# A change to a kernel

A Trainium2 kernel in Tile. Each change is traced through the code before it is run; then its result is given, and at the end why.

## The inputs

From the reference program:

~~~python
D_MODEL = 1024
BATCH = 1
SEQ = 512
DEPTH = 2
A_GROUPS = 8
A_GROUP_DIM = 64
A_WIDTH = A_GROUPS * A_GROUP_DIM
A_CHUNK = 128
B_HEADS = 8
B_HEAD_DIM = 64
B_WIDTH = B_HEADS * B_HEAD_DIM
B_BRANCHES = ((128, 1), (512, 4), (2048, 16))
B_BLOCK = 128
C_HEADS = 4
C_DK = 128
C_DV = 256
C_GATE_RANK = 16
C_TAU = 16.0
C_CHUNK = 64
D_FF = 2816
CONV_W = 3
EPS = 1e-6
NEG = -1e30
N_EVEN = (DEPTH + 1) // 2
N_ODD = DEPTH // 2
EVEN_IN = 2 * A_WIDTH + 3 * B_WIDTH
ODD_IN = 2 * C_HEADS * C_DK + 2 * C_HEADS * C_DV + C_GATE_RANK
N_HEADS_ATTN = 8
HEAD_DIM = 64
N_KV_GROUPS = 2
HEADS_PER_GROUP = N_HEADS_ATTN // N_KV_GROUPS
D_ATTN = N_HEADS_ATTN * HEAD_DIM
D_KV = N_KV_GROUPS * HEAD_DIM
D_CONV = D_MODEL - D_ATTN
CONV_WIDTH = 3
CMP_BLOCK = 32
CMP_STRIDE = 16
CMP_OVERLAP = CMP_BLOCK // CMP_STRIDE
CMP_HIDDEN = 256
SEL_BLOCK = 64
SEL_RATIO = SEL_BLOCK // CMP_STRIDE
N_SELECT = 16
WINDOW = 512
Q_BLOCK = 128
ROPE_THETA = 500000.0
ROPE_DIM = HEAD_DIM // 4
NEG_INF = -1e30
def setup_inputs(seed=0):
    out = dict(first_inputs(seed))
    for name, value in second_inputs(seed + 1).items():
        if name != "x":
            out[name + "_2"] = value
    return out
def setup_inputs(seed=0):
    import zlib
    import numpy as np
    out = dict(_drawn_inputs(seed))
    spreads = {}
    factors = {'ev_a_ln_b': 8.0,
     'ev_q_g': 5.195,
     'ev_k_g': 4.489,
     'ffn_conv_b': 4.357,
     'cmp_pe_k_2': 8.0,
     'cmp_pe_v_2': 2.941,
     'ffn2_norm_post_2': 2.714}
    for name, (base, spread) in spreads.items():
        noise = np.random.default_rng([zlib.crc32(name.encode()), seed]).standard_normal(out[name].shape)
        drawn = base * np.exp(spread * noise) if base else spread * noise
        out[name] = __import__('jax').numpy.asarray(drawn.astype(out[name].dtype))
    for name, factor in factors.items():
        out[name] = (out[name] * factor).astype(out[name].dtype)
    return out
~~~

## The kernel

This version passes the check below. Parts that the changes do not touch are left out, as marked.

~~~python
from contextlib import ExitStack
import heapq
import math
import concourse.bass as bass
import concourse.tile as tile
from concourse import mybir
F32 = mybir.dt.float32
F32R = mybir.dt.float32r
I32 = mybir.dt.int32
AF = mybir.ActivationFunctionType
ALU = mybir.AluOpType
AX = mybir.AxisListType
S = 512
D = 1024
NT = 4
KB = 8
FF = 2816
FB = 22
EPS = 1e-6
def rows(ap, n):
    return bass.AP(tensor=ap.tensor, offset=ap.offset, ap=[[0, 128], [1, n]])
HALF = [slice(0, 512), slice(512, 1024)]
def tok(t):
    return slice(t * 128, t * 128 + 128)
class Core:
    def __init__(self, ctx, tc):
        self.tc, self.nc = tc, tc.nc
        pool = lambda name, **k: ctx.enter_context(tc.tile_pool(name=name, **k))
        self.const = pool("const", bufs=1)
        self.res = pool("res", bufs=1)
        self.arena = pool("arena", bufs=1)
        self.wraw = pool("wraw", bufs=2)
        self.wsp = pool("wsp", bufs=11)
        self.tmp = pool("tmp", bufs=2)
        self.tiny = pool("tiny", bufs=3)
        self.diag = pool("diag", bufs=3)
        self.psum = pool("psum", bufs=8, space=bass.MemoryType.PSUM)
        self.mhalf = self.const.tile([128, 1], F32, name="mhalf")
        self.nc.vector.memset(self.mhalf, -0.5)
        self.x = [self.res.tile([128, D], F32, name=f"x{t}") for t in range(NT)]
        self.clk, self.seq, self.queue, self.inside = 0.0, 0, [], False
    def after(self, us, fn, tag=None):
        self.seq += 1
        heapq.heappush(self.queue, (self.clk + us, self.seq, tag, fn))
    def pop(self):
        fn = heapq.heappop(self.queue)[3]
        was, self.inside = self.inside, True
        fn()
        self.inside = was
    def tick(self):
        while not self.inside and self.queue and self.queue[0][0] <= self.clk:
            self.pop()
    def ensure(self, tag):
        while any(e[2] == tag for e in self.queue):
            self.pop()
    def flush(self):
        while self.queue:
            self.pop()
    def mm(self, out, a, b, start, stop, us=None, loose=False):
        r = self.nc.tensor.matmul(out, a, b, start=start, stop=stop, skip_group_check=loose)
        n = 1
        for d in b.shape[1:]:
            n *= d
        self.clk += us if us is not None else max(n, 128) * 0.42e-3
        self.tick()
        return r
    def tr(self, out, src):
        self.clk += 0.213
        self.nc.tensor.transpose(out, src, self.ident)
        self.tick()
    def mm3(self, out, a, b, start, stop):
        self.mm(out, a[0], b[0], start, False)
        self.mm(out, a[0], b[1], False, False)
        return self.mm(out, a[1], b[0], False, stop)
    def bank(self, shape=(128, 512)):
        return self.psum.tile(list(shape), F32, name="ps")
    def big(self, shape, dtype=F32, name="big"):
        return self.arena.tile(list(shape), dtype, name=name, tag="big", bufs=4)
    def mid(self, shape, dtype=F32, name="mid"):
        return self.arena.tile(list(shape), dtype, name=name, tag="mid", bufs=7)
    def small(self, n, name="sm"):
        return self.arena.tile([128, n], F32, name=name, tag="sm", bufs=1)
    def load(self, ap, shape):
        raw = self.wraw.tile(list(shape), F32, name="raw")
        self.nc.sync.dma_start(raw, ap)
        return raw
    def split_to(self, hi, lo, src):
        self.nc.scalar.copy(hi, src)
        self.nc.vector.tensor_sub(lo, src, hi.bitcast(F32))
    def piece(self, src):
        hi = self.wsp.tile(list(src.shape), F32R, name="wh")
        lo = self.wsp.tile(list(src.shape), F32R, name="wl")
        self.split_to(hi, lo, src)
        return hi, lo
    def rstd(self, ss, n, w, k=1.0):
        nc = self.nc
        r = self.tiny.tile([128, w], F32, name="rstd")
        nc.vector.tensor_scalar(r, ss, 1.0 / (n * k * k), EPS / (k * k), op0=ALU.mult, op1=ALU.add)
        nc.gpsimd.tensor_tensor(r, r, self.mhalf.to_broadcast([128, w]), op=ALU.pow)
        return r
    def new_xt(self):
        self.xh = self.big([128, KB, S], F32R, "xth")
        self.xl = self.big([128, KB, S], F32R, "xtl")
    def put_x(self, t, b, ps):
        dst = (slice(None), slice(4 * b, 4 * b + 4), tok(t))
        self.split_to(self.xh[dst], self.xl[dst], ps)
    def inv(self, ss, eps):
        nc = self.nc
        m = self.tiny.tile([128, 1], F32, name="rstd")
        nc.vector.tensor_scalar(m, ss[:, 0:1], ss[:, 1:2], eps, op0=ALU.add, op1=ALU.add)
        nc.gpsimd.tensor_tensor(m, m, self.mhalf, op=ALU.pow)
        return m
    def norm_in(self, t, g, wait, put, acc=None):
        nc = self.nc
        x = self.x[t]
        acc = acc or [self.bank() for _ in range(2)]
        xp = self.tmp.tile([128, D], F32, name="xn")
        ss = self.tiny.tile([128, 2], F32, name="ss2")
# ... lines 119 to 123 left out
        dg = self.diag.tile([128, 128], F32, name="dg")
        self.normed = nc.vector.tensor_scalar(dg, self.ident, r, None, op0=ALU.mult).ins
        def pe():
            for b in range(2):
                ps = self.bank((128, 4, 128))
                for j in range(4):
                    self.mm(ps[:, j], xp[:, tok(4 * b + j)], dg, True, True, us=0.213)
                put(t, b, ps)
        self.after(wait, pe, ("xt", t))
    def new_forms(self):
        self.sums = []
        self.raw4 = self.big([128, 4, 4, 256], F32, "raw4")
        self.forms = {}
        for n in ("11", "12", "22", "s1", "s2", "s3", "s4"):
            f = self.mid([128, 2, 4, 256], F32R, "f" + n)
            self.forms[n] = f[:, 0], f[:, 1]
    def put_forms(self, t, b, ps):
# ... lines 141 to 143 left out
        def form(n, src):
            self.split_to(self.forms[n][0][:, :, c], self.forms[n][1][:, :, c], src)
# ... lines 146 to 151 left out
        else:
            a21 = self.a21
            form("22", ps)
            def sums():
                nc.vector.tensor_add(q[2], ps, q[2])
                form("s1", q[2])
                nc.vector.tensor_sub(q[3], q[2], q[0])
                form("s2", q[3])
                nc.vector.tensor_sub(q[0], q[0], a21)
                form("s3", q[0])
                nc.gpsimd.tensor_sub(q[1], q[1], q[3])
                form("s4", q[1])
            self.sums.append(sums)
    def need_x(self, *ts):
        for t in ts:
            self.ensure(("xt", t))
    def outproj(self, wd, n, part, late, finish, order=None):
        acc = [[self.bank() for _ in range(2)] for _ in range(NT)]
        hs, ws, raw = [], [], None
        def step(t, k):
            for b in range(2):
                self.mm3(acc[t][b], (hs[k][0][:, tok(t)], hs[k][1][:, tok(t)]), ws[k][b], k == 0, k == n - 1)
        for k in range(n):
            f = order[k] if order else k
            if k % 2 == 0:
                raw = self.load(wd[f * 128:f * 128 + 256].rearrange("(k p) c -> p k c", p=128), (128, 2, D))
            ws.append([self.piece(raw[:, k % 2, HALF[b]]) for b in range(2)])
            hs.append(part(f))
            if k < n - late:
                for t in range(NT):
                    step(t, k)
        finish.start()
        for t in range(NT):
            for k in range(n - late, n):
                step(t, k)
            finish(t, acc[t])
    def proj_tok(self, w, c0, n, evac, tok_outer=False):
        ws = []
        for q in range(2):
            raw = self.load(w[q * 512:q * 512 + 512, c0:c0 + n].rearrange("(k p) c -> p k c", p=128), (128, 4, n))
            ws += [self.piece(raw[:, r]) for r in range(4)]
        def step(ps, t, k):
            self.mm3(ps[:, :n], (self.xh[:, k, tok(t)], self.xl[:, k, tok(t)]), ws[k], k == 0, k == KB - 1)
        if tok_outer:
            for t in range(NT):
                self.need_x(t)
                ps = self.bank()
                for k in range(KB):
                    step(ps, t, k)
                    yield
                evac(t, ps)
        else:
            self.need_x(*range(NT))
            ps = [self.bank() for _ in range(NT)]
            for k in range(KB):
                for t in range(NT):
                    step(ps[t], t, k)
                    yield
            for t in range(NT):
                evac(t, ps[t])
    def proj_feat(self, w, c0, n, evac):
        self.need_x(*range(NT))
        raw = self.load(w[:, c0:c0 + n].rearrange("(k p) c -> p k c", p=128), (128, KB, n))
        w2 = [self.piece(raw[:, 4 * q:4 * q + 4]) for q in range(2)]
        ps = self.bank()
        for k in range(KB):
            self.mm3(ps[:n], [w[:, k % 4] for w in w2[k // 4]], (self.xh[:, k], self.xl[:, k]), k == 0, k == KB - 1)
            yield
        evac(ps)
    def ffn(self, wg, wu, wd, finish, conv=None, late=4):
        nc, tc = self.nc, self.tc
        h3 = [self.big([128, 8, S], F32, f"h{j}") for j in range(3)]
        gr = self.big([128, 4, 2, S], F32, "gr")
        if conv is not None:
            cw = self.small(4 * FB).rearrange("p (j f) -> p j f", j=4)
            nc.sync.dma_start(cw, conv)
        X = self.forms
        def hp(p):
            return h3[p // 4][:, 2 * (p % 4):2 * (p % 4) + 2]
        def weights(w, p):
            raw = self.load(w[:, p * 256:p * 256 + 256].rearrange("(k p) c -> p k c", p=128), (128, KB, 256))
# ... lines 233 to 238 left out
            nc.gpsimd.tensor_sub(b21, b11, b21)
            def rest():
                for i, src in ((6, b11), (7, b12), (3, b22)):
                    r[i] = self.piece(src)
            return r, b21, rest
        def prod(bank, c0, form, w, start):
            f = X[form]
            out = bank[:, c0:c0 + 256]
            for k in range(4):
                a, b = (w[0][:, k], w[1][:, k]), (f[0][:, k], f[1][:, k])
                self.mm(out, a[0], b[0], start and k == 0, False, loose=True)
                self.mm(out, a[0], b[1], False, False, loose=True)
                self.mm(out, a[1], b[0], False, k == 3, loose=True)
        todo = [(w, n, p) for p in range(FB // 2) for n, w in ((0, wg), (1, wu))]
        live, ahead = {}, 2
        def quad(d, j, e):
            return d[:, j].rearrange("p (a e c) -> p a e c", a=2, e=2)[:, :, e]
        def half(bank, e):
            return bank[:, 256 * e:256 * e + 256].rearrange("p (a c) -> p a c", a=2)
        def first(m):
            w, n, p = todo[m]
            r, b21, rest = weights(w, p)
            s = live[m] = Unit(w=r, b21=b21, rest=rest, a=self.bank(), c=self.bank())
            s.d = hp(p) if n else gr[:, p % 4]
            s.q = [[quad(s.d, j, e) for j in range(2)] for e in range(2)]
            prod(s.a, 0, "11", r[1], True)
            nc.scalar.copy(s.q[0][0], half(s.a, 0))
            prod(s.c, 0, "12", r[2], True)
            nc.vector.tensor_add(s.q[0][0], half(s.c, 0), s.q[0][0])
        def second(m):
            s = live[m]
            s.w[4] = self.piece(s.b21)
            prod(s.c, 256, "22", s.w[4], True)
        def middle(m):
            s = live[m]
            s.rest()
            s.b = self.bank()
            prod(s.b, 0, "s1", s.w[5], True)
# ... lines 277 to 284 left out
        def last(m):
# ... lines 286 to 294 left out
            else:
                c = self.tmp.tile([128, 2, S], F32, name="xn")
                for j in range(2):
                    f = 2 * p + j
                    nc.scalar.activation(c[:, j], g[:, j], AF.Identity, bias=cw[:, 3, f:f + 1], scale=cw[:, 2, f:f + 1])
                    for e in (1, 2):
                        nc.vector.scalar_tensor_tensor(c[:, j, e:], g[:, j, :S - e], cw[:, 2 - e, f:f + 1], c[:, j, e:],
                                                       op0=ALU.mult, op1=ALU.add)
                nc.scalar.activation(g, c, AF.Silu)
# ... lines 304 to 321 left out
        def part(f):
            q = jit[f // 2 % 2][:, f % 2]
            self.split_to(q[:, 0], q[:, 1], h3[f // 8][:, f % 8])
            return q[:, 0], q[:, 1]
        self.outproj(wd, FB, part, late, finish)
    def stack_q(self, q2, t, pt):
        nc = self.nc
        for e in range(2):
            src = pt[e * 64:e * 64 + 64]
            nc.scalar.copy(q2[0:64, e::2, tok(t)], src)
            nc.vector.tensor_sub(q2[64:128, e::2, tok(t)], src, q2[0:64, e::2, tok(t)].bitcast(F32))
    def attend(self, units, mask8, srings, prings, depth=3, fill=None, share=0.0):
        nc = self.nc
        ns, np_ = len(srings), len(prings)
        def scores(m, u):
            n = max(256, (u.i + 1) * 128)
            ps = self.bank()
            self.mm(ps[:, :n], u.q, u.kh[:, :n], True, False)
            self.mm(ps[:, :n], u.q, u.kl[:, :n], False, True)
            s = srings[m % ns]
            nm = self.tiny.tile([128, 1], F32, name="nm")
            den = self.tiny.tile([128, 1], F32, name="den")
# ... lines 344 to 347 left out
            rec = self.tiny.tile([128, 1], F32, name="rec")
            nc.vector.reciprocal(rec, den)
            dg = self.diag.tile([128, 128], F32, name="dg")
            if u.gate is None:
                nc.gpsimd.tensor_scalar(dg, self.ident, rec, None, op0=ALU.mult)
            else:
                nc.gpsimd.tensor_scalar(dg, self.ident, rec, u.gate, op0=ALU.mult, op1=ALU.mult)
            return lambda: probs(m, u, s, dg)
        def probs(m, u, s, dg):
            pt = self.bank()
            for j in range(u.i + 1):
                self.mm(pt[:, tok(j)], s[:, tok(j)], dg, True, True, us=0.213)
            hi, lo = prings[m % np_]
            n = (u.i + 1) * 128
            self.split_to(hi[:, :n], lo[:, :n], pt[:, :n])
            return lambda: values(u, hi, lo)
        def values(u, hi, lo):
            po = u.out()
            dst = po.tile[:64, tok(u.i)]
            with ExitStack() as st:
                if po.last is not None:
                    st.enter_context(self.tc.issue_after(po.last.ins))
                for j in range(u.i + 1):
# ... lines 371 to 373 left out
                    po.last = self.mm(dst, vl, hi[:, tok(j)], False, u.stop and j == u.i, us=0.056)
            if u.done is not None:
                u.done()
        s1, s2 = [], []
        def turn():
            if s1:
                s2.append(s1.pop(0)())
            if len(s2) > 1 or not s1:
                s2.pop(0)()
            if fill is not None:
                fill(share)
        for m, u in enumerate(units):
            if u.before is not None:
                u.before()
            s1.append(scores(m, u))
            if len(s1) >= depth:
                turn()
        while s1 or s2:
            turn()
class Finish:
    def __init__(self, k, post=None, scale=1.0, pre=None, out=None, forms=False):
        self.k, self.post, self.scale, self.pre, self.out, self.forms = k, post, scale, pre, out, forms
        self.fresh, self.mix = True, None
    def start(self):
        self.buf = self.k.big([128, 2, D], F32, "gains")
        for e, g in enumerate((self.post, self.pre)):
            if g is not None:
                self.k.nc.sync.dma_start(self.buf[:, e], rows(g, D))
    def __call__(self, t, acc):
        k, nc = self.k, self.k.nc
        x = k.x[t]
        if self.mix is not None:
            yc, rs = self.mix
            for b in range(2):
# ... lines 408 to 412 left out
        else:
            post = self.buf[:, 0]
            sq = k.tmp.tile([128, D], F32, name="xn")
            ss = k.tiny.tile([128, 2], F32, name="ss2")
# ... lines 417 to 422 left out
            for b in range(2):
                nc.vector.scalar_tensor_tensor(x[:, HALF[b]], acc[b], r, x[:, HALF[b]], op0=ALU.mult, op1=ALU.add)
                if self.out is not None:
                    nc.sync.dma_start(self.out[tok(t), HALF[b]], x[:, HALF[b]])
        if self.out is None:
            if self.fresh:
                (k.new_forms if self.forms else k.new_xt)()
                self.fresh = False
            k.norm_in(t, self.buf[:, 1], 6 if self.post is not None else 4,
                      k.put_forms if self.forms else k.put_x, acc)
class Bank:
    def __init__(self, tile):
        self.tile, self.last = tile, None
class Unit:
    def __init__(self, **k):
        self.gate = self.done = self.before = None
        self.start = self.stop = True
        self.__dict__.update(k)
def go(gen):
    for _ in gen:
        pass
def even_mixer(k, p, late, finish):
# ... lines 445 to 460 left out
    aT = k.mid([128, NT, 512], F32, "aT")
    go(k.proj_tok(p["w_in"], 0, 512, lambda t, ps: nc.scalar.activation(ug[:, t], ps, AF.Gelu), tok_outer=True))
    def ev_v(t, ps):
        g = k.tmp.tile([128, 512], F32, name="xn")
        nc.scalar.activation(g, ps, AF.Gelu)
        st = k.tiny.tile([128, 6], F32, name="st")
        mv = k.tiny.tile([128, 2], F32, name="mv")
        nc.vector.bn_stats(st, g)
        nc.vector.bn_aggr(mv, st)
        r = k.rstd(mv[:, 1:2], 1.0, 1)
        nc.vector.tensor_scalar(g, g, mv[:, 0:1], r, op0=ALU.subtract, op1=ALU.mult)
        nc.vector.tensor_mul(g, g, lg)
        nc.vector.tensor_add(g, g, lb)
        k.split_to(vnh[:, t], vnl[:, t], g)
    go(k.proj_tok(p["w_in"], 512, 512, ev_v, tok_outer=True))
    wsr = k.load(p["wsT"], (128, 8, 128))
    nc.vector.tensor_mul(wsr, wsr, low.unsqueeze(1).to_broadcast([128, 8, 128]))
    ws = [k.piece(wsr[:, 4 * q:4 * q + 4]) for q in range(2)]
    def chunk(f):
# ... lines 480 to 486 left out
        def pe():
            pt = k.bank()
            for t in range(NT):
                k.tr(pt[:, tok(t)], ug[:, t, tok(f)])
            nc.scalar.copy(aT[:, f], pt)
        k.after(3, pe, "a")
    for f in range(4):
        k.after(8 + 3 * f, lambda f=f: chunk(f), "a")
    q2 = k.big([128, 8, S], F32R, "q2")
    kn = k.mid([128, NT, 8, 64], F32, "kn")
    def qk_norm(ps, g, dst):
        p3 = ps.rearrange("p (h c) -> p h c", h=8)
        sq = k.tmp.tile([128, 512], F32, name="xn")
        nc.scalar.activation(sq, ps, AF.Square)
        ss = k.tiny.tile([128, 8], F32, name="ss8")
        nc.vector.reduce_sum(ss, sq.rearrange("p (h c) -> p h c", h=8), axis=AX.X)
        r = k.rstd(ss, 64, 8)
        nc.vector.tensor_mul(dst, p3, r.unsqueeze(2).to_broadcast([128, 8, 64]))
        nc.vector.tensor_mul(dst, dst, g.unsqueeze(1).to_broadcast([128, 8, 64]))
    def ev_q(t, ps):
        qn = k.tmp.tile([128, 8, 64], F32, name="xn")
        qk_norm(ps, gq, qn)
        def pe():
            pt = k.bank((128, 4, 128))
            for j in range(4):
                k.tr(pt[:, j], qn[:, 2 * j:2 * j + 2])
            k.stack_q(q2, t, pt)
        k.after(4, pe, "q")
    go(k.proj_tok(p["w_in"], 1024, 512, ev_q))
    go(k.proj_tok(p["w_in"], 1536, 512, lambda t, ps: qk_norm(ps, gk, kn[:, t])))
    vhl = k.big([128, 2, NT, 512], F32R, "vhl")
    vh, vl = vhl[:, 0], vhl[:, 1]
    go(k.proj_tok(p["w_in"], 2048, 512, lambda t, ps: k.split_to(vh[:, t], vl[:, t], ps)))
    k.flush()
    oT = k.mid([128, NT, 512], F32, "oT")
    khr = k.mid([128, NT, S], F32R, "khr")
    klr = k.mid([128, NT, S], F32R, "klr")
    srb = k.big([128, KB, S], F32, "srb")
    prb = k.big([128, KB, S], F32R, "prb")
    def keys(h):
        kd = k.tmp.tile([128, NT, 2, 64], F32, name="xn")
        nc.gpsimd.tensor_copy(kd, kn[:, :, h].unsqueeze(2).to_broadcast([128, NT, 2, 64]))
        def pe():
            pk = k.bank()
            for t in range(NT):
                k.tr(pk[:, tok(t)], kd[:, t])
            k.split_to(khr[:, h % 4], klr[:, h % 4], pk)
        return pe
    units, kf = [], {}
    for h in range(8):
        po = Bank(None)
        def out(po=po):
            if po.tile is None:
                po.tile = k.bank()
            return po
        def done(po=po, h=h):
            b = (h % 2) * 64
            nc.scalar.copy(oT[b:b + 64, h // 2], po.tile[:64])
        for i in range(NT):
            u = Unit(q=q2[:, h, tok(i)], kh=khr[:, h % 4], kl=klr[:, h % 4], i=i, out=out,
                     v=lambda j, h=h: (vh[:, j, h * 64:h * 64 + 64], vl[:, j, h * 64:h * 64 + 64]))
            if i == 3:
                u.done = done
            if i == 0 and h < 7:
                u.before = lambda h=h: kf.update({h + 1: keys(h + 1)})
            if i == 2 and h < 7:
                u.before = lambda h=h: kf[h + 1]()
            units.append(u)
    keys(0)()
    k.attend(units, mask8, [srb[:, j] for j in range(8)], [(prb[:, j], prb[:, 4 + j]) for j in range(4)])
    hs = k.big([128, 8, S], F32R, "hs")
    def part(f):
        hh, hl = hs[:, f % 4], hs[:, 4 + f % 4]
        k.split_to(hh, hl, aT[:, f] if f < 4 else oT[:, f - 4])
        return hh, hl
    k.outproj(p["w_out"], 8, part, late, finish)
def gla_mixer(k, p, late, finish):
    nc, tc = k.nc, k.tc
    SC = 128 ** -0.5
    v = k.big([128, NT, D], F32, "v")
    wa = k.tmp.tile([16, 512], F32, name="xn")
    nc.sync.dma_start(wa, p["w_a2"])
    sm = k.small(4 + 16)
    bat = sm[:, 0:4]
    dec = sm[:, 4:20].rearrange("p (h t) -> p h t", h=4)
    nc.sync.dma_start(bat, p["ba"])
    def ev_v(t, ps, c):
        nc.scalar.copy(v[:, t, c:c + 512], ps)
    go(k.proj_tok(p["w_in"], 1024, 512, lambda t, ps: ev_v(t, ps, 0), tok_outer=True))
    b = k.mid([128, 4, S], F32, "b")
    la = k.mid([128, 4, S], F32, "la")
    ga = k.tmp.tile([16, S], F32, name="xn")
    def ev_ga(ps):
        nc.scalar.copy(ga, ps[:16])
        k.after(2, log_a, "ga")
    def log_a():
        pre = []
# ... lines 584 to 591 left out
        for h in range(4):
            for t in range(NT):
                nc.vector.tensor_tensor_scan(b[:, h, tok(t)], k.ones.to_broadcast([128, 128]), la[:, h, tok(t)], 0.0,
                                             op0=ALU.mult, op1=ALU.add)
    go(k.proj_feat(p["w_in"], 3072, 16, ev_ga))
    go(k.proj_tok(p["w_in"], 1536, 512, lambda t, ps: ev_v(t, ps, 512)))
    k.ensure("ga")
    qt = k.mid([128, 4, S], F32, "qt")
    kt = k.mid([128, 4, S], F32, "kt")
# ... lines 601 to 604 left out
    def exps(h):
        bh = b[:, h].rearrange("p (t c) -> p t c", t=NT)
        d = k.tmp.tile([128, NT, 128], F32, name="xn")
        d2 = k.tmp.tile([128, NT, 128], F32, name="xn")
# ... lines 609 to 615 left out
        nc.gpsimd.tensor_copy(dec[:, h], bh[:, :, 127])
        return d, d2, f, bh
    def ev_q(ps, h):
        d, d2, f, bh = e[h]
        p3 = ps.rearrange("p (t c) -> p t c", t=NT)
        q3 = qt[:, h].rearrange("p (t c) -> p t c", t=NT)
        nc.vector.scalar_tensor_tensor(q3, p3, SC, d, op0=ALU.mult, op1=ALU.mult)
        nc.vector.scalar_tensor_tensor(bh, p3, SC, bh, op0=ALU.mult, op1=ALU.mult)
        k.split_to(qsh[:, h], qsl[:, h], b[:, h])
    def ev_k(ps, h):
        d, d2, f, bh = e[h]
        p3 = ps.rearrange("p (t c) -> p t c", t=NT)
        nc.vector.tensor_mul(kt[:, h].rearrange("p (t c) -> p t c", t=NT), p3, d2)
        nc.vector.tensor_mul(ks[:, h].rearrange("p (t c) -> p t c", t=NT), p3, f)
    for h in range(4):
        e[h] = exps(h)
        go(k.proj_feat(p["w_in"], tok(h).start, 128, lambda ps: ev_q(ps, h)))
        go(k.proj_feat(p["w_in"], 512 + tok(h).start, 128, lambda ps: ev_k(ps, h)))
    rr = k.big([128, 2, NT, 512], F32, "r")
    r = [rr[:, c] for c in range(2)]
    for c in range(2):
        go(k.proj_tok(p["w_in"], 2048 + 512 * c, 512, lambda t, ps: nc.scalar.activation(r[c][:, t], ps, AF.Silu)))
    k.flush()
    H = k.big([128, KB * S], F32R, "H")
    L = k.big([128, KB * S], F32R, "L")
# ... lines 641 to 643 left out
    nc.sync.dma_start(low, p["low"])
    cut = lambda c, n: (H[:, c:c + n], L[:, c:c + n])
    def scores(t):
        ps = k.bank((128, 4, 128))
        for h in range(4):
            k.mm(ps[:, h], kt[:, h, tok(t)], qt[:, h, tok(t)], True, True, us=0.22)
        am = k.tmp.tile([128, 4, 128], F32, name="xn")
        nc.gpsimd.memset(am, 0.0)
        nc.vector.copy_predicated(am, low.bitcast(I32).unsqueeze(1).to_broadcast([128, 4, 128]), ps)
        k.split_to(*[a.rearrange("p (h c) -> p h c", h=4) for a in cut(3072 + 512 * (t % 2), 512)], am)
    def keys(t):
        ps = k.bank()
        for h in range(4):
            k.tr(ps[:, tok(h)], ks[:, h, tok(t)])
        k.split_to(*cut(1024 + 512 * (t % 2), 512), ps)
    def vals(t):
        k.split_to(*cut(0, 1024), v[:, t])
    def update(t):
        for g in range(2):
            ps = k.bank((128, 2, 256))
            for h in (2 * g, 2 * g + 1):
                c = 1024 + 512 * (t % 2) + 128 * h
                k.mm3(ps[:, h - 2 * g], cut(c, 128), cut(256 * h, 256), True, True)
                if t == 0:
                    nc.vector.tensor_copy(st[:, h], ps[:, h - 2 * g])
                else:
                    nc.vector.scalar_tensor_tensor(st[:, h], st[:, h], dec[:, h, t:t + 1], ps[:, h - 2 * g],
                                                   op0=ALU.mult, op1=ALU.add)
    def outs(t):
        for g in range(2):
# ... lines 674 to 680 left out
            y = k.tmp.tile([128, 2, 256], F32, name="xn")
            ss = k.tiny.tile([128, 2], F32, name="ss2")
# ... lines 683 to 691 left out
    def turn(t):
        if not out:
            oh = k.big([128, KB, S], F32R, "oh")
            out["h"] = [oh[:, 0:4], oh[:, 4:8]]
            out["l"] = k.big([128, KB, S], F32R, "ol")
        for g in range(2):
            ps = k.bank((128, 4, 128))
            for j in range(4):
                k.tr(ps[:, j], r[g][:, t, tok(j)])
            k.split_to(out["h"][g][:, :, tok(t)], out["l"][:, 4 * g:4 * g + 4, tok(t)], ps)
# ... lines 702 to 704 left out
    for t in range(NT):
# ... lines 706 to 714 left out
        if t == NT - 1:
            for j in range(NT):
                turn(j)
    k.outproj(p["w_out"], 8, lambda f: (out["h"][f // 4][:, f % 4], out["l"][:, f]), late, finish)
NCMP = 31
def rope_tables(k, pos, inv_freq):
    nc = k.nc
    c16 = k.const.tile([128, NT, 16], F32, name="c16")
    s16 = k.const.tile([128, NT, 16], F32, name="s16")
    pi = k.tmp.tile([128, NT], I32, name="xn")
# ... lines 725 to 730 left out
    nc.vector.tensor_mul(ang, pf.unsqueeze(2).to_broadcast([128, NT, 8]), fr.unsqueeze(1).to_broadcast([128, NT, 8]))
    big = 1.5 * 2.0 ** 23
    nc.vector.tensor_scalar(q, ang, 1.0 / (2 * math.pi), None, op0=ALU.mult)
    nc.vector.tensor_scalar(q, q, big, None, op0=ALU.add)
    nc.vector.tensor_scalar(q, q, -big, None, op0=ALU.add)
    rest, part = 2 * math.pi, ang
    for bits in (5, 13, 21, None):
        c = rest if bits is None else math.floor(rest * 2.0 ** bits) / 2.0 ** bits
        rest -= c
        nc.vector.scalar_tensor_tensor(r, q, -c, part, op0=ALU.mult, op1=ALU.add)
        part = r
    lim = 3.1415925
    nc.vector.tensor_scalar(r, r, -lim, lim, op0=ALU.max, op1=ALU.min)
    nc.scalar.activation(s16[:, :, 8:16], r, AF.Sin)
    nc.vector.tensor_scalar(s16[:, :, 0:8], s16[:, :, 8:16], -1.0, None, op0=ALU.mult)
# ... lines 746 to 748 left out
    nc.vector.tensor_copy(c16[:, :, 8:16], c16[:, :, 0:8])
    return c16, s16
def hybrid_mixer(k, p, cs, late, finish):
    nc, tc = k.nc, k.tc
    w_in = p["w_in"]
    c16, s16 = cs
    cst = k.mid([128, 2048], F32, "cst")
    at = [0]
    def cell(*sh):
        n = math.prod(sh)
        c = cst[:, at[0]:at[0] + n]
        at[0] += n
        if len(sh) > 1:
            names = "abcd"[:len(sh)]
            c = c.rearrange(f"p ({' '.join(names)}) -> p {' '.join(names)}", **dict(zip(names, sh)))
        return c
    small = {}
    for n, sh in (("pe", (2, 16)), ("cw", (3, 4)), ("gn", (8,)), ("cm", (NT, NCMP)), ("rv", (1,)), ("causal", (640,))):
        small[n] = cell(*sh)
        nc.sync.dma_start(small[n], p[n])
    causal = small["causal"]
    w2k, w2v = cell(2, 2, 64), cell(2, 64)
    for e in range(2):
# ... lines 772 to 777 left out
    k2 = k.mid([128, 4, S], F32, "k2")
    kkt = k.big([128, 2, 4, S], F32R, "kk")
    vvt = k.mid([128, 2, NT, 2, 128], F32R, "vv")
    kk, vv = (kkt[:, 0], kkt[:, 1]), (vvt[:, 0], vvt[:, 1])
    misc = k.mid([128, 2048], F32, "misc")
    pc = misc[:, 0:1024].rearrange("p (g s) -> p g s", g=2)
    ring = [misc[:, 1024 + 256 * e:1280 + 256 * e] for e in range(4)]
    kds = [z.rearrange("p (g e c) -> p g e c", g=2, e=2) for z in ring]
    scs = [z.rearrange("p (h n) -> p h n", h=8) for z in ring]
    count = [0]
    def rope(x, t, nh):
        a, b = ra[:, :nh], rb[:, :nh]
        g = nc.gpsimd
        bc = lambda z, c0, c1: z[:, t, c0:c1].unsqueeze(1).to_broadcast([128, nh, c1 - c0])
        g.tensor_mul(a, x[:, :, 0:16], bc(c16, 0, 16))
        g.tensor_mul(b[:, :, 0:8], x[:, :, 8:16], bc(s16, 0, 8))
        g.tensor_mul(b[:, :, 8:16], x[:, :, 0:8], bc(s16, 8, 16))
        g.tensor_add(x[:, :, 0:16], a, b)
    def keys(t, src, kind):
        kd = kds[count[0] % 4]
        count[0] += 1
        nc.scalar.copy(kd, src.rearrange("p (g c) -> p g c", g=2).unsqueeze(2).to_broadcast([128, 2, 2, 64]))
        rope(kd.rearrange("p g e c -> p (g e) c"), t, 4)
        def pe():
            ps = k.bank((128, 4, 128))
            for g in range(2):
                k.tr(ps[:, g], kd[:, g])
            k.split_to(kk[0][:, 2 * kind:2 * kind + 2, tok(t)], kk[1][:, 2 * kind:2 * kind + 2, tok(t)],
                       ps[:, :2])
        k.after(3, pe, ("kk", t))
    def ev_b(t, ps):
        cd = k.tmp.tile([128, 4, 2, 64], F32, name="xn")
        nc.scalar.copy(cd, ps[:, 0:256].rearrange("p (g c) -> p g c", g=4).unsqueeze(2).to_broadcast([128, 4, 2, 64]))
        def pe():
            pk = k.bank((128, 4, 128))
            for c in range(4):
                k.tr(pk[:, c], cd[:, c])
            c0 = t * 128
            nc.scalar.copy(k2[0:64, :, c0:c0 + 128], pk[0:64])
            e = 1 if t == 0 else 0
            nc.vector.tensor_copy(k2[64:128, :, c0 + e - 1:c0 + 127], pk[64:128, :, e:])
        k.after(1.5, pe, "k2")
        keys(t, ps[:, 256:384], 0)
        k.split_to(vv[0][:, t, 0], vv[1][:, t, 0], ps[:, 384:512])
    go(k.proj_tok(w_in, 512, 512, ev_b, tok_outer=True))
    flat = {}
    def flats(kind):
        f = k.tmp.tile([128, 16, 2, NCMP], F32, name="xn")
        for g in range(2):
            for u in range(2):
                src = k2[:, 2 * kind + g, 16 * u:496 + 16 * u].rearrange("p (n l e) -> p l n e", n=NCMP, l=8)
                nc.vector.tensor_add(f[:, 8 * u:8 * u + 8, g], src[:, :, :, 0],
                                     small["pe"][:, kind, 8 * u:8 * u + 8].unsqueeze(2).to_broadcast([128, 8, NCMP]))
        dst = k.mid([128, 16, 2, 2 * NCMP], F32R, "flat")
        k.split_to(dst[:, :, 0], dst[:, :, 1], f.rearrange("p l g n -> p l (g n)"))
        flat[kind] = dst
    def flats2():
        k.ensure("k2")
        flats(0)
        flats(1)
    k.after(4, flats2, "fl")
    def ev_c(t, ps):
        keys(t, ps[:, 0:128], 1)
        k.split_to(vv[0][:, t, 1], vv[1][:, t, 1], ps[:, 128:256])
        nc.scalar.activation(gs[:, t], ps[:, 256:280], AF.Exp, scale=-1.0)
        nc.vector.tensor_scalar(gs[:, t], gs[:, t], 1.0, None, op0=ALU.add)
        nc.vector.reciprocal(gs[:, t], gs[:, t])
    go(k.proj_tok(w_in, 1024, 280, ev_c, tok_outer=True))
    def ev_a(t, ps):
        rq = k.tmp.tile([128, 8, 64], F32, name="xn")
        nc.scalar.copy(rq, ps.rearrange("p (h c) -> p h c", h=8))
        def raw():
            pt = k.bank((128, 4, 128))
            for j in range(4):
                k.tr(pt[:, j], rq[:, 2 * j:2 * j + 2])
            nc.scalar.copy(qr[:, :, tok(t)], pt)
            rope(rq, t, 8)
            k.after(3, turned, ("q", t))
        def turned():
            pt = k.bank((128, 4, 128))
            for j in range(4):
                k.tr(pt[:, j], rq[:, 2 * j:2 * j + 2])
            k.stack_q(q2, t, pt)
        k.after(1, raw, ("q", t))
    q2 = k.big([128, 8, S], F32R, "q2")
    qr = k.mid([128, 4, S], F32, "qr")
    go(k.proj_tok(w_in, 0, 512, ev_a, tok_outer=True))
    k.ensure("fl")
    nc.gpsimd.memset(kc, 0.0)
    def hidden(kind, w1):
        ps = k.bank()
        for q in range(2):
            raw = k.load(w1[q * 1024:q * 1024 + 1024].rearrange("(l p) c -> p l c", p=128), (128, 8, 256))
            for r in range(4):
                w = k.piece(raw[:, 2 * r:2 * r + 2])
                for l in range(2):
                    m = 8 * q + 2 * r + l
                    f = flat[kind][:, m].rearrange("p e c -> p (e c)")
                    k.mm(ps[:124, :256], f, w[0][:, l], m == 0, False)
                    k.mm(ps[:124, :256], f, w[1][:, l], False, m == 15)
                    yield
        h = k.tmp.tile([124, 256], F32, name="xn")
        nc.scalar.copy(h, ps[:124, :256])
        k.after(2, lambda: turned_h(kind, h), "pc")
    def turned_h(kind, h):
        ps = k.bank((128, 2, 2, 62))
        for c in range(2):
            k.clk += 0.21
            nc.tensor.transpose(ps[:, c].rearrange("p e n -> p (e n)"), h[:, tok(c)], k.ident[:124, :124])
        nc.scalar.copy(hk, ps[:, :, 0])
        nc.vector.tensor_add(hk, ps[:, :, 1], hk)
        v = nc.vector
        v.tensor_mul(hu, hk, hk)
        v.tensor_scalar(hu, hu, 0.044715, 1.0, op0=ALU.mult, op1=ALU.add)
        v.tensor_mul(hu, hu, hk)
        nc.scalar.activation(hu, hu, AF.Exp, scale=-2 * (2 / math.pi) ** 0.5)
        v.tensor_scalar(hu, hu, 1.0, None, op0=ALU.add)
        v.reciprocal(hu, hu)
        if kind == 0:
            v.tensor_mul(hk, hk, hu)
        else:
            hv = k.tmp.tile([128, 2, 2, 4, 32], F32, name="xn")
            nc.gpsimd.memset(hv, 0.0)
            for a in range(4):
                v.tensor_mul(hv[:, :, :, a, 0:NCMP], hk.rearrange("p c (g n) -> p c g n", g=2),
                             hu.rearrange("p c (g n) -> p c g n", g=2))
        k.after(7, comp_k if kind == 0 else lambda: comp_v(hv), "pc")
    def comp_k():
        ps = k.bank((128, 2, NCMP))
        for c in range(2):
            k.mm(ps, w2k[:, c], hk[:, c], c == 0, c == 1, us=0.21)
        nc.vector.tensor_copy(kc[0:64, :, 0:NCMP], ps[0:64])
        nc.scalar.copy(kc[64:128, :, NCMP:62], ps[64:128])
        for t in range(NT):
            k.after(2.5 + 2 * t, lambda t=t: comp_scores(t), "pc")
    def comp_v(hv):
        for g in range(2):
            ps = k.bank()
            for c in range(2):
                k.mm(ps[:, :64], hv[:, c, g], w2v[:, c], c == 0, c == 1, us=0.43)
            nc.vector.tensor_copy(vc[:, g], ps[:, :64])
    def comp_scores(t):
        ps = k.bank((128, 4, 128))
        for j in range(4):
            k.mm(ps[:, j, 0:62], qr[:, j, tok(t)], kc[:, j // 2], True, True, us=0.21)
        sc = scs[t]
        nc.gpsimd.memset(sc[:, :, NCMP:32], 0.0)
        s4 = sc.rearrange("p (j e) n -> p j e n", j=4)[:, :, :, 0:NCMP]
        nc.vector.tensor_add(s4, ps[:, :, 0:62].rearrange("p j (e n) -> p j e n", e=2),
                             small["cm"][:, t].unsqueeze(1).unsqueeze(1).to_broadcast([128, 4, 2, NCMP]))
        s3 = sc[:, :, 0:NCMP]
        mx = k.tiny.tile([128, 8], F32, name="mx")
        nc.vector.reduce_max(mx, s3, axis=AX.X)
        nc.vector.tensor_sub(s3, s3, mx.unsqueeze(2).to_broadcast([128, 8, NCMP]))
        nc.scalar.activation(s3, s3, AF.Exp, scale=0.125)
        den = k.tiny.tile([128, 8], F32, name="den8")
        nc.vector.reduce_sum(den, s3, axis=AX.X)
        nc.vector.reciprocal(den, den)
        nc.vector.tensor_mul(den, den, gs[:, t].rearrange("p (h b) -> p h b", b=3)[:, :, 0])
        if t == 0:
            nc.vector.tensor_scalar(den, den, small["rv"], None, op0=ALU.mult)
        nc.vector.tensor_mul(s3, s3, den.unsqueeze(2).to_broadcast([128, 8, NCMP]))
        def turn():
            ps = k.bank((128, 2, 128))
            for g in range(2):
                k.tr(ps[:, g], sc[:, 4 * g:4 * g + 4])
            nc.scalar.copy(pc[:, :, tok(t)], ps)
        k.after(6, turn, "pc")
    def others():
        yield from hidden(0, p["w1_k"])
        yield from hidden(1, p["w1_v"])
        yield from conv_steps(k, p, small["cw"], small["gn"], w_in)
    rest = others()
    def fill(us):
        end = k.clk + us
        while k.clk < end:
            if next(rest, 0) is None:
                continue
            break
    p["sq"] = misc[:, 1536:2048]
    oT = k.mid([128, 4, S], F32, "oT")
    oq = misc[:, 1024:1536]
    pr = k.mid([128, 4, S], F32R, "pr")
    sr = k.mid([128, 4, S], F32, "sr")
    units, dones = [], []
    for h in range(8):
        g, b = h // 4, (h % 2) * 64
        po = Bank(None)
        def out(po=po):
            if po.tile is None:
                po.tile = k.bank()
            return po
        def done(po=po, h=h, g=g, b=b):
            a = 32 * (h % 4)
            with tc.issue_after(po.last.ins):
                k.mm(po.tile[:64], vc[a:a + 32, g], pc[a:a + 32, g], False, True, us=0.86)
            nc.scalar.copy(oT[b:b + 64, h // 2], po.tile[:64])
            if h % 2:
                squares(k, oq, oT[:, h // 2], h == 1)
        def both(last=done, h=h):
            dones.append(last)
            if h % 2:
                k.ensure("pc")
                while dones:
                    dones.pop(0)()
        for i in range(NT):
            for kind in range(2):
                u = Unit(q=q2[:, h, tok(i)], kh=kk[0][:, 2 * kind + g], kl=kk[1][:, 2 * kind + g], i=i, out=out,
                         gate=gs[:, i, 3 * h + 1 + kind:3 * h + 2 + kind], start=False, stop=False,
                         v=lambda j, kind=kind, g=g: tuple(z[:, j, kind, g * 64:g * 64 + 64] for z in vv))
                if i == 0 and kind == 0:
                    u.start = True
                if h == 0 and kind == 0:
                    u.before = lambda i=i: (k.ensure(("q", i)), k.ensure(("kk", i)))
                if i == NT - 1 and kind == 1:
                    u.done = both
                units.append(u)
    k.attend(units, causal, [sr[:, j] for j in range(4)], [(pr[:, 2 * j], pr[:, 2 * j + 1]) for j in range(2)],
             fill=fill, share=1.2)
    go(rest)
    k.flush()
    hs = k.big([128, 4, 2, S], F32R, "hs")
    ss = k.bank()
    for t in range(NT):
        k.mm(ss[:, t:t + 1], oq[:, tok(t)], k.ones, True, True, us=0.06)
    finish.mix = p["yc"], k.rstd(ss[:, 0:NT], 512, NT)
    def part(f):
        gained(k, hs[:, f], oT[:, f], small["gn"][:, f:f + 1])
        return hs[:, f, 0], hs[:, f, 1]
    k.outproj(p["w_out"], 4, part, late, finish)
def gained(k, dst, src, g):
    k.nc.scalar.activation(dst[:, 0], src, AF.Copy, scale=g)
    k.nc.vector.scalar_tensor_tensor(dst[:, 1], src, g, dst[:, 0].bitcast(F32), op0=ALU.mult, op1=ALU.subtract)
def squares(k, acc, src, first):
    if first:
        k.nc.scalar.activation(acc, src, AF.Square)
    else:
        sq = k.tmp.tile([128, S], F32, name="xn")
        k.nc.scalar.activation(sq, src, AF.Square)
        k.nc.gpsimd.tensor_add(acc, acc, sq)
def conv_steps(k, p, cw, gn, w_in):
    nc = k.nc
    cv = k.mid([128, 4, S], F32, "cv")
    for f in range(4):
        keep = {}
        def ev(ps, n):
            keep[n] = ps
        yield from k.proj_feat(w_in, 1816 + 128 * f, 128, lambda ps: ev(ps, "c"))
        u = k.tmp.tile([128, S], F32, name="xn")
        nc.scalar.copy(u, keep["c"])
        yield from k.proj_feat(w_in, 2328 + 128 * f, 128, lambda ps: ev(ps, "x"))
        nc.vector.tensor_mul(u, keep["x"], u)
        y = cv[:, f]
        nc.scalar.activation(y, u, AF.Copy, scale=cw[:, 2, f:f + 1])
        for j in (1, 2):
            nc.vector.scalar_tensor_tensor(y[:, j:], u[:, :S - j], cw[:, 2 - j, f:f + 1], y[:, j:],
                                           op0=ALU.mult, op1=ALU.add)
        yield from k.proj_feat(w_in, 1304 + 128 * f, 128, lambda ps: ev(ps, "b"))
        nc.vector.tensor_mul(y, keep["b"], y)
        for e in ((), (0, 1), (2,), (3,))[f]:
            squares(k, p["sq"], cv[:, e], e == 0)
    yc = p["yc"] = k.big([128, NT, D], F32, "yc")
    hc = k.big([128, 4, 2, S], F32R, "hc")
    ws, rs = [], []
    for e in range(2):
        raw = k.load(p["w_out"][512 + 256 * e:768 + 256 * e].rearrange("(k p) c -> p k c", p=128), (128, 2, D))
        ws += [[k.piece(raw[:, j, HALF[b]]) for b in range(2)] for j in range(2)]
    for f in range(4):
        gained(k, hc[:, f], cv[:, f], gn[:, 4 + f:5 + f])
    def norm():
        ss = k.bank()
        for t in range(NT):
            k.mm(ss[:, t:t + 1], p["sq"][:, tok(t)], k.ones, True, True, us=0.06)
        rs.append(k.rstd(ss[:, 0:NT], 512, NT))
    k.after(3, norm, "cn")
    for t in range(NT):
        for b in range(2):
            ps = k.bank()
            for f in range(4):
                k.mm3(ps, (hc[:, f, 0, tok(t)], hc[:, f, 1, tok(t)]), ws[f][b], f == 0, f == 3)
                yield
            k.ensure("cn")
            nc.scalar.activation(yc[:, t, HALF[b]], ps, AF.Copy, scale=rs[0][:, t:t + 1])
LATE = 4
DEPTH = 2
FFN_N = ("w_gate", "w_up", "w_down")
def program(tc, a, out):
    with ExitStack() as ctx:
# ... lines 1066 to 1069 left out
        k.ident = k.const.tile([128, 128], F32, name="ident")
        nc.sync.dma_start(k.ident, a["ident"])
        k.ones = k.const.tile([128, 1], F32, name="ones")
# ... lines 1073 to 1078 left out
        for l in range(DEPTH):
            fin = Finish(k, pre=a["norm_ffn_g"][l], forms=True)
            if l % 2 == 0:
                p = {n: a["ev_" + n] for n in ("w_in", "ln_g", "ln_b", "wsT", "bsT", "q_g", "k_g", "w_out")}
                p.update(mask8=a["mask8"], low=a["low"])
                even_mixer(k, p, LATE, fin)
            else:
                p = {n: a["od_" + n] for n in ("w_in", "w_a2", "ba", "head_g", "w_out")}
                p.update(low=a["low"])
                gla_mixer(k, p, LATE, fin)
# ... lines 1089 to 1091 left out
        for l in range(DEPTH):
            k.ffn(*[a[f"ffn1_{n}_2"][l] for n in FFN_N],
                  Finish(k, post=a["ffn1_norm_post_2"][l], scale=0.5, pre=a["mix_norm_pre_2"][l]), late=LATE)
            p = {n: a[m][l] for n, m in (("w_in", "w_in_2"), ("w1_k", "cmp_w1_k_2"), ("w2_k", "cmp_w2_k_2"),
                                         ("w1_v", "cmp_w1_v_2"), ("w2_v", "cmp_w2_v_2"), ("w_out", "w_out_2"),
                                         ("pe", "pe_2"), ("cw", "cw_2"), ("gn", "gn_2"))}
            p.update(cm=a["cm"], rv=a["rv"], causal=a["causal"])
            hybrid_mixer(k, p, cs, LATE,
# ... lines 1100 to 1105 left out
def arrays(i):
    import numpy as np
    i = {n: np.asarray(v) for n, v in i.items()}
    a = {n: i[n] for n in ("norm_mix_g", "norm_ffn_g", "ffn_w_gate", "ffn_w_up", "ffn_w_down", "positions_2",
# ... lines 1110 to 1113 left out
    a["x"] = i["x"][0]
    for n, m in (("w_in", "w_in"), ("ln_g", "a_ln_g"), ("ln_b", "a_ln_b"), ("q_g", "q_g"), ("k_g", "k_g"),
                 ("w_out", "w_out")):
        a["ev_" + n] = i["ev_" + m][0]
    a["ev_wsT"] = i["ev_a_ws"][0].transpose(2, 0, 1)
    a["ev_bsT"] = i["ev_a_bs"][0].T
    for n in ("w_in", "w_a2", "head_g", "w_out"):
        a["od_" + n] = i["od_" + n][0]
    a["od_ba"] = i["od_b_a"][0].reshape(4, 128).T
# ... lines 1123 to 1139 left out
    a["inv_freq"] = np.float32(500000.0) ** (-np.arange(8, dtype=np.float32) * np.float32(2.0) / np.float32(16))
    return {n: np.ascontiguousarray(v) for n, v in a.items()}
def kernel(**inputs):
    import concourse.bacc as _bacc
    from concourse.bass_utils import run_bass_kernel_spmd as _run
    nc = _bacc.Bacc("TRN2", target_bir_lowering=False, num_devices=1)
    feed, a = {}, {}
    for n, v in arrays(inputs).items():
        feed[f"in_{n}_dram"] = v
        a[n] = nc.dram_tensor(f"in_{n}_dram", v.shape, mybir.dt.from_np(v.dtype), kind="ExternalInput").ap()
    out = nc.dram_tensor("out_0_dram", (1, S, D), F32, kind="ExternalOutput").ap()
    with tile.TileContext(nc, schedule_with_timeline_sim=True) as tc:
        program(tc, a, out[0])
    r = _run(nc, [feed], core_ids=[0])
    return r.results[0]["out_0_dram"]
~~~

## The check

Each version is built for the chip and then run in the instruction-level simulator with its race detector on. The run must end, and the outputs must be finite and agree with the reference within bounds. A version can fail by a data race, a semaphore race, a deadlock, NaN or inf, wrong values, a read of memory that it has not written, or a refusal by the build. The simulator fills memory that was never written with NaN and refuses most reads of bytes that still belong to an earlier tile. Tile gives a tile its slot at its first write; tiles of one tag take their slots in the order in which the code first writes them, while other ready work may be reordered; a deadlock over slots is found when the kernel is built.

## Change 1, to the kernel above

~~~diff
--- before.py
+++ after.py
@@ -1,6 +1,7 @@
 from contextlib import ExitStack
 import heapq
 import math
+from itertools import chain
 import concourse.bass as bass
 import concourse.tile as tile
 from concourse import mybir
@@ -859,10 +860,6 @@
                 k.tr(pt[:, j], rq[:, 2 * j:2 * j + 2])
             k.stack_q(q2, t, pt)
         k.after(1, raw, ("q", t))
-    q2 = k.big([128, 8, S], F32R, "q2")
-    qr = k.mid([128, 4, S], F32, "qr")
-    go(k.proj_tok(w_in, 0, 512, ev_a, tok_outer=True))
-    k.ensure("fl")
     nc.gpsimd.memset(kc, 0.0)
     def hidden(kind, w1):
         ps = k.bank()
@@ -943,11 +940,16 @@
                 k.tr(ps[:, g], sc[:, 4 * g:4 * g + 4])
             nc.scalar.copy(pc[:, :, tok(t)], ps)
         k.after(6, turn, "pc")
-    def others():
-        yield from hidden(0, p["w1_k"])
-        yield from hidden(1, p["w1_v"])
-        yield from conv_steps(k, p, small["cw"], small["gn"], w_in)
-    rest = others()
+    q2 = k.big([128, 8, S], F32R, "q2")
+    qr = k.mid([128, 4, S], F32, "qr")
+    comp = iter(())
+    for n, _ in enumerate(k.proj_tok(w_in, 0, 512, ev_a, tok_outer=True)):
+        if n == 8:
+            k.ensure("fl")
+            comp = chain(hidden(0, p["w1_k"]), hidden(1, p["w1_v"]))
+        next(comp, 0), next(comp, 0)
+    go(comp)
+    rest = conv_steps(k, p, small["cw"], small["gn"], w_in)
     def fill(us):
         end = k.clk + us
         while k.clk < end:
@@ -988,7 +990,7 @@
                 if i == 0 and kind == 0:
                     u.start = True
                 if h == 0 and kind == 0:
-                    u.before = lambda i=i: (k.ensure(("q", i)), k.ensure(("kk", i)))
+                    u.before = lambda i=i: [k.ensure(z) for z in (("q", i), ("kk", i), ("kk", max(i, 1)))]
                 if i == NT - 1 and kind == 1:
                     u.done = both
                 units.append(u)
~~~

### Trace

1. The hunks in order.
 - Import: `chain` is added.
 - Second hunk: the allocations of `q2` (tag big) and `qr` (tag mid), the q projection and `k.ensure("fl")` leave their place before `hidden`.
 - Third hunk: after the definition of `comp_scores`, `q2` and `qr` are made. The q projection is then driven by a loop that advances `comp` (both `hidden` generators) twice per trip from n == 8. `rest` becomes `conv_steps` alone. This touches PSUM tag ps, wsp tags wh/wl, raw, tmp tag xn, `qr`, `kc`, `hk`, `hu`, `scs` and `pc`.
 - Fourth hunk: `u.before` also ensures `("kk", max(i, 1))`.

2. Names. `comp_scores` is a closure over `qr`, and `raw` and `turned` of `ev_a` are closures over `qr` and `q2`; both are bound before the loop runs any of them. `kc` is cleared by `nc.gpsimd.memset(kc, 0.0)` before the loop. `flat[kind]` is filled by `flats2`, queued 4 us after the `ev_b` projection and also ensured at n == 8, before the first `next` of `hidden`. Those reads have their writers.

3. Weight slots. `proj_tok` holds 8 `wh` and 8 `wl` for the whole loop, of 11 each, which leaves 3 for `hidden`. Do 3 suffice? Each piece [128, 2, 256] is 512 floats, like a [128, 512] piece, and serves two yields (four matmuls). Piece 4 needs piece 1 released, and piece 1's last matmul does not depend on piece 4. The raw tag has 2 slots, and the projection's two raws are fully split before its first yield. No cycle shows.

4. PSUM. Held at once: one bank for the projection, one for `hidden`, and short-lived ones for a popped closure. That stays well inside 8.

5. Clock model, needed because closures are traced when `clk` reaches their time. A projection step is 3 matmuls of 512 columns: 0.645. A `hidden` yield is 2 matmuls of 256 columns: 0.215, so two yields give 0.43. A `hidden` call has 2·4·2 = 16 yields, thus 8 trips. Start at clk 0 with about two `kk` closures pending (0.43 each). At n = 8, clk is near 6.0, and `evac(0)` has just queued raw0 for 7.0.

6. First trips with `comp`. At n = 8 raw0 pops at 7.1, costs 0.85 and queues turned0, which pops at n = 11. Eight trips of 1.075 plus 1.7 bring n = 16 to 16.3. There `evac(1)` writes rq1, raw1 is due 17.3, and `hidden(0)` ends at about 17.0 with `turned_h(0)` due 19.0. In xn, rq1 and h0 are live: two tiles in two slots.

7. Middle trips. raw1 pops near 17.4 and ends 18.2. `turned_h(0)` pops at 19.0, ends 19.4 and queues `comp_k` for 26.4 (`k.after(7, ...)`). turned1 costs 0.85 at n = 19. At n = 23, `comp_k` pops at about 26.6 and ends at 27.0. It then runs `k.after(2.5 + 2 * t, lambda t=t: comp_scores(t), "pc")`: due 29.5, 31.5, 33.5 and 35.5.

8. Last trips. At n = 24, near 27.45, `evac(2)` queues raw2 for 28.45, and `hidden(1)` ends with `turned_h(1)` due 30.1. `comp` is now empty, so a trip costs 0.645 plus pops.
 - n = 25: raw2 ends 29.4; `comp_scores(0)` pops at 29.6 (0.84); `turned_h(1)` follows, ending 30.85.
 - n = 26 ends 31.5.
 - n = 27: `comp_scores(1)` pops at 31.7, turned2 ends 33.4, `comp_scores(2)` pops at 33.6; the trip ends 34.7.
 - n = 28 ends 35.3.
 - n = 29: the first matmul gives 35.5, and `comp_scores(3)` pops.

9. What does `comp_scores(3)` read? `k.mm(ps[:, j, 0:62], qr[:, j, tok(t)], kc[:, j // 2], ...)` with t = 3: columns 384 to 511 of each of the four rows of `qr`. The only writer is `nc.scalar.copy(qr[:, :, tok(t)], pt)` in `raw` of `ev_a(3)`. `ev_a(3)` runs from `evac(t, ps)` after the yield n = 31, and `raw` is queued 1 us later still. From n = 29 there remain over two trips (about 1.7), the 0.84 of the scores and that 1 us. The read is thus traced 3 to 4 us of `clk` before the write.

10. Does anything hold it back? `comp_scores` has no `ensure(("q", t))`; its tag is "pc", and `tick` pops by time alone. The ensure of `("q", i)` lives in `u.before`, which only runs in `attend`. For the old order, the whole projection was over and `evac(3)` done before `hidden` gave its first matmul, so more than 7 us separated raw3 from these scores. In the new code Tile sees a read first and a later write, so it orders the write after the read rather than the reverse. The gap does not close.

11. Is the 0.02 margin at n = 29 decisive? No. If `comp_scores(3)` slipped a trip or even two, it would still pop in the matmuls of n = 30 or 31, all before `evac(3)`. For t = 2, raw2 is traced near 28.5 and the read near 33.6, so that is sound. Only t = 3 is early.

12. State of those bytes. `qr` is a fresh mid tile; raw0, raw1 and raw2 wrote tok(0) to tok(2). Tok(3) of all 128 partitions holds NaN or what an earlier mid tile left. Either way the matmul reads bytes its tile has not written.

13. Remaining places. xn: rq2 and h1, then rq2 and hv, then hv and rq3, never three waiting on each other. `sq` and `oq` alias `scs` slots, but `sq` is first written after 48 conv steps (about 31 us), and `oq` after `k.ensure("pc")`. The added `("kk", max(i, 1))` covers the 256-column minimum in `scores` for i = 0 and only makes closures earlier. Left-out lines of `scores` and `values` do not bear on `qr`.

14. Weighing. Slots, banks and aliases show no fault. The read of `qr[:, j, 384:512]` at `comp_scores(3)` precedes its writer in traced order whatever the schedule, and it is met before any output could be compared. The forecast is a refusal over memory not yet written by its tile, rather than a later NaN.

Verdict before the run: it reads memory that it has not written, or goes out of bounds (chance of passing: 4 in 100).

### Result

The version read memory that it had not written, or went out of bounds.

~~~text
RuntimeError: Attempt to read data for sbuf tensor qr_16102 (id: 2071) accessed memory that's potentially conflicting with
  - jit_14735 (line 81, 
~~~

## Trying a fix

Steps 9 and 12 found it: `comp_scores(3)` reads the unwritten last columns of `qr_16102` (id 2071), whose bytes still count as belonging to the earlier tile `jit_14735`. Line 81 goes with `jit_14735`; the message is cut there. The scores must be queued after the q projection ends.

~~~diff
--- before.py
+++ after.py
@@ -906,6 +906,4 @@
         nc.vector.tensor_copy(kc[0:64, :, 0:NCMP], ps[0:64])
         nc.scalar.copy(kc[64:128, :, NCMP:62], ps[64:128])
-        for t in range(NT):
-            k.after(2.5 + 2 * t, lambda t=t: comp_scores(t), "pc")
     def comp_v(hv):
         for g in range(2):
@@ -950,4 +948,7 @@
         next(comp, 0), next(comp, 0)
     go(comp)
+    k.ensure("pc")
+    for t in range(NT):
+        k.after(2.5 + 2 * t, lambda t=t: comp_scores(t), "pc")
     rest = conv_steps(k, p, small["cw"], small["gn"], w_in)
     def fill(us):
~~~

`raw` of `ev_a(3)` is due at most 1 us after the loop and the first score 2.5 us after it, so all of `qr` is written first. `k.ensure("pc")` also settles `comp_k` and `comp_v`. The last `turn` is due near 15 us, before `sq` is written after 48 conv steps of about 31 us. The remaining risk is a slot cycle or a fault that the refusal hid; two `xn` slots still seem enough. Chance of passing: 85 in 100.

The patched version passed the check.

The run confirms the later queueing; the patched version was not run on a chip. It cures the order: `raw` for t = 3 is popped before any score. It gives up overlapping `comp_scores` with the q projection. `k.ensure("pc")`, never tested alone, also pulls `comp_v` ahead of its 7 us delay. `hk` still relies on the clock alone: `comp_k` must pop before `turned_h(1)` overwrites it.

## Why change 1 failed

Tile orders a read behind a write only if the write is traced first, and `tick` pops by time alone. Before the change, `go(k.proj_tok(w_in, 0, 512, ev_a, tok_outer=True))` finished before `hidden` began. An ensure inside `comp_scores` alone would find nothing queued at n = 29, since `ev_a(3)` has not run. By the code a chip would be harmed: the emitted order gives the matmul stale bytes as queries (not run).

The trace in hindsight. The forecast was right. Steps 8 to 10 decided it. Step 9 is false in one number: the read "is thus traced 3 to 4 us of `clk` before the write". It left out the `turn` closures and `comp_v` (1.72, due 37.9), which also pop in between. Recounted, `evac(3)` falls near 41.1 and `raw` for t = 3 is due near 42.1, about 6.5 after the read at 35.5; the order is unchanged. The result settles step 12's alternative: an earlier tile's bytes, not unwritten NaN. Steps 3, 4 and 13 found no fault in slots, banks and aliases; the refusal came at run time, so the build did complete, and the patched version passed with the same tiles and slot counts, though its scores are traced later.

To carry over. When a producer loop is interleaved with closures popped by an estimated clock, find for each consumer closure the writer of every index it reads, and check that this writer is traced first: either the consumer is queued with a due time later than a writer that is already queued or traced, or an ensure on the writer runs before the read and after the writer is queued.
